# A change to a kernel

A Trainium2 kernel in Tile. Each change is traced through the code before it is run; then its result is given, and at the end why.

## The inputs

From the reference program:

~~~python
D_MODEL = 2048
BATCH = 1
SEQ = 512
DEPTH = 1
N_MIXERS = 3
PLE_DIM = 256
D_FF = 4 * D_MODEL
CHUNK = 64
EPS = 1e-6
GLA_HEADS = 4
GLA_DK = D_MODEL // 2 // GLA_HEADS
GLA_DV = D_MODEL // GLA_HEADS
GLA_GATE_RANK = 16
GLA_GATE_NORM = 16.0
HGRN_EXPAND = 128
HGRN_HEADS = D_MODEL // HGRN_EXPAND
HGRN_DK = HGRN_EXPAND
HGRN_DV = D_MODEL // HGRN_HEADS
SSM_EXPAND = 2
SSM_DINNER = SSM_EXPAND * D_MODEL
SSM_HEADDIM = 64
SSM_HEADS = SSM_DINNER // SSM_HEADDIM
SSM_GROUPS = 8
SSM_STATE = 128
SSM_CONV = 4
SSM_CONV_DIM = SSM_DINNER + 2 * SSM_GROUPS * SSM_STATE
N_GLA = len(range(0, DEPTH, N_MIXERS))
N_HGRN = len(range(1, DEPTH, N_MIXERS))
N_SSM = len(range(2, DEPTH, N_MIXERS))
kernel_name = 'hybrid_gla_hgrn2_mamba2_trunk'
~~~

The reference program's inputs, by name, type and shape:

~~~text
x: float32 [1, 512, 2048]
p: float32 [1, 1, 512, 256]
norm_mix: float32 [1, 2048]
norm_mlp: float32 [1, 2048]
norm_ple: float32 [1, 2048]
norm_final: float32 [2048]
w_up: float32 [1, 2048, 8192]
w_down: float32 [1, 8192, 2048]
w_ple_proj: float32 [1, 256, 2048]
w_ple_gate: float32 [1, 2048, 2048]
gla_w_in: float32 [1, 2048, 6160]
gla_w_gk2: float32 [1, 16, 1024]
gla_b_gk: float32 [1, 1024]
gla_gn: float32 [1, 512]
gla_w_out: float32 [1, 2048, 2048]
hgrn_lb_logits: float32 [1, 2048]
hgrn_w_in: float32 [0, 2048, 8192]
hgrn_gn: float32 [0, 128]
hgrn_w_out: float32 [0, 2048, 2048]
ssm_w_in: float32 [0, 2048, 10304]
ssm_conv_w: float32 [0, 4, 6144]
ssm_conv_b: float32 [0, 6144]
ssm_dt_bias: float32 [0, 64]
ssm_a_log: float32 [0, 64]
ssm_d: float32 [0, 64]
ssm_norm: float32 [0, 4096]
ssm_w_out: float32 [0, 4096, 2048]
~~~

## The kernel

This version passes the check below. Parts that the changes do not touch are left out, as marked.

~~~python
from contextlib import ExitStack
import numpy as np
import concourse.bass as bass
import concourse.tile as tile
from concourse import mybir
from concourse._compat import with_exitstack
F32 = mybir.dt.float32
F32R = mybir.dt.float32r
U8 = mybir.dt.uint8
I32 = mybir.dt.int32
AF = mybir.ActivationFunctionType
ALU = mybir.AluOpType
P = 128
T = 512
D = 2048
DFF = 8192
NK = D // P
NTT = T // P
H = 4
DK = 256
DV = 512
RANK = 16
PLE = 256
EPS = 1e-6
QUARTERS = (16, 4, 1)
REGIONS = ((0, 96), (96, 160), (160, 192))
NKP = NK // 2
HT = T // 2
NG = DFF // 256
SLICES = (3, 3, 3, 3, 4)
PLAIN = (0, 3, 7)
_INS = [
    "x", "p", "norm_mix", "norm_mlp", "norm_ple", "norm_final", "w_up", "w_down",
    "w_ple_proj", "w_ple_gate", "gla_w_in", "gla_w_gk2", "gla_b_gk", "gla_gn", "gla_w_out",
]
def shape_constants():
    ident = np.eye(P, dtype=np.float32)
    restart = np.ones((P, T), np.float32)
    restart[:, ::P] = 0.0
    s = np.arange(P)[:, None]
    masks = []
    for h in QUARTERS:
        m = np.zeros((P, 2, 192), np.float32)
        for i, (a, b) in enumerate(REGIONS):
            blk = np.arange(b - a) // ((3 - i) * h)
            m[:, :, a:b] = ((s // (4 * h) == blk) & (s % (4 * h) // h == i))[:, None, :]
        masks.append(m.reshape(P, -1))
    masks.append(np.tile(np.eye(P, dtype=np.float32), (1, NTT)))
    return ident, restart, np.ascontiguousarray(np.concatenate(masks, axis=1))
@with_exitstack
def trunk_kernel(ctx, tc, a, out):
    nc = tc.nc
    const = ctx.enter_context(tc.tile_pool(name="const", bufs=1))
    wpool = ctx.enter_context(tc.tile_pool(name="wpool", bufs=1))
    spool = ctx.enter_context(tc.tile_pool(name="spool", bufs=34))
    small = ctx.enter_context(tc.tile_pool(name="small", bufs=8))
    scope = ExitStack()
    acon = scope.enter_context(tc.tile_pool(name="acon", bufs=1))
    apool = scope.enter_context(tc.tile_pool(name="apool", bufs=2))
    mm = ctx.enter_context(tc.tile_pool(name="mm", bufs=6, space=bass.MemoryType.PSUM))
    at = ctx.enter_context(tc.tile_pool(name="at", bufs=2, space=bass.MemoryType.PSUM))
    dram = ctx.enter_context(tc.tile_pool(name="dram", bufs=1, space=bass.MemoryType.DRAM))
    def slot(shape, name, dtype=F32):
        return spool.tile(shape, dtype, tag="s", name=name)
    def tiny(shape, name):
        return small.tile(shape, F32, tag="tiny", name=name)
    def bank(name):
        return mm.tile([P, 512], F32, tag="mm", name=name)
    def abank(name):
        return at.tile([P, 512], F32, tag="at", name=name)
    ident = const.tile([P, P], F32, name="ident")
    nc.sync.dma_start(ident, a["c_ident"])
    ones = const.tile([P, P], F32, name="ones")
    nc.vector.memset(ones, 1.0)
    VOFF = {}
    vcols = const.tile([P, 64], F32, name="vcols")
    off = 0
    for n in ("norm_mix", "norm_mlp", "norm_ple", "gla_b_gk", "gla_gn"):
        VOFF[n] = off
        off += a[n].shape[1] // P
    vrows = [const.tile([n, P], F32, name=f"vrows{b}") for b, n in enumerate((16, off - 16))]
    for n in VOFF:
        k = a[n].shape[1] // P
        eng, dst = (nc.scalar, vrows[0]) if n == "norm_mix" else (nc.gpsimd, vrows[1][VOFF[n] - 16:VOFF[n] - 16 + k, :])
        eng.dma_start(dst, a[n].rearrange("o (k p) -> (o k) p", p=P))
    def vec_columns(b):
        n, o = ((16, 0), (off - 16, 16))[b]
        ps = bank(f"ps_vec{b}")
        nc.tensor.transpose(out=ps[:, :n], in_=vrows[b], identity=ident[:n, :n])
        nc.vector.tensor_copy(vcols[:, o:o + n], ps[:, :n])
    def vec(n, k):
        return vcols[:, VOFF[n] + k:VOFF[n] + k + 1]
    restart = acon.tile([P, T], F32, name="restart")
    masks = acon.tile([P, 384 * len(QUARTERS) + T], U8, name="masks")
    att_diag = acon.tile([P, T], F32, name="att_diag")
    warm = bank("ps_warm")
    for _ in range(9):
        nc.tensor.matmul(warm[:, :P], lhsT=ones, rhs=ones, start=True, stop=True)
    xT_d = dram.tile([NK, P, T], F32, name="xT_d")
    gated_d = dram.tile([NK, P, T], F32, name="gated_d")
    h_d = dram.tile([NKP, P, 2, T], F32, name="h_d")
    z_d = dram.tile([NG, P, 2, T], F32, name="z_d")
    wpool.tile([P, 2048], F32, tag="raw", name="raw_size", bufs=3)
    def wtile(shape, tag, name, dtype=F32):
        return wpool.tile(shape, dtype, tag=tag, name=name, bufs={"raw": 3, "whi": 4, "wlo": 4, "ld": 2}[tag])
    def load_w(src, shape, name):
        raw = wtile(shape, "raw", f"raw_{name}")
        nc.sync.dma_start(raw, src)
        hi = wtile(shape, "whi", f"whi_{name}", F32R)
        nc.scalar.copy(hi, raw)
        lo = wtile(shape, "wlo", f"wlo_{name}", F32R)
        nc.vector.tensor_tensor(out=lo, in0=raw, in1=hi.bitcast(F32), op=ALU.subtract)
        return hi, lo
    def w_rows(w, k0, nk, c0, nc_):
        return w[k0 * P:(k0 + nk) * P, c0:c0 + nc_].rearrange("(k p) c -> p k c", p=P)
    def mm3(ps, wa, wb, first, last):
        nc.tensor.matmul(ps, lhsT=wa[0], rhs=wb[0], start=first, stop=False)
        nc.tensor.matmul(ps, lhsT=wa[0], rhs=wb[1], start=False, stop=False)
        nc.tensor.matmul(ps, lhsT=wa[1], rhs=wb[0], start=False, stop=last)
    def hl(t):
        return t[:, 0, :], t[:, 1, :]
    def step(bg):
        if bg is not None:
            next(bg, None)
    def proj_a(w, k0, xs, c0, ncols, evac, bg=None, name="pa"):
        n = len(xs)
        for g in range(ncols // 256):
            pss = [bank(f"ps_{name}{g}_{i}") for i in range(2)]
            for k4 in range(n // 4):
                hi, lo = load_w(w_rows(w, k0 + 4 * k4, 4, c0 + 256 * g, 256), [P, 4, 256], f"{name}{g}_{k4}")
                for kk in range(4):
                    k = 4 * k4 + kk
                    for i in range(2):
                        s = slice(i * P, (i + 1) * P)
                        mm3(pss[i], (hi[:, kk, s], lo[:, kk, s]), hl(xs[k]), k == 0, k == n - 1)
                step(bg)
            for i in range(2):
                evac(2 * g + i, pss[i])
    def proj_b(w, xs, c0, evac, bg=None, name="pb"):
        n = len(xs)
        pss = [bank(f"ps_{name}_{t}") for t in range(NTT)]
        for k2 in range(n // 2):
            hi, lo = load_w(w_rows(w, 2 * k2, 2, c0, 512), [P, 2, 512], f"{name}_{k2}")
            for kk in range(2):
                k = 2 * k2 + kk
                for t in range(NTT):
                    s = slice(t * P, (t + 1) * P)
                    xh, xl = hl(xs[k])
                    mm3(pss[t], (xh[:, s], xl[:, s]), (hi[:, kk, :], lo[:, kk, :]), k == 0, k == n - 1)
            step(bg)
        for t in range(NTT):
            evac(t, pss[t])
    def rstd_of(ssum, n, w, name):
        ms = tiny([P, w], f"ms_{name}")
        nc.vector.tensor_scalar(out=ms, in0=ssum, scalar1=1.0 / n, scalar2=EPS, op0=ALU.mult, op1=ALU.add)
        hb = small.tile([P, w], I32, tag="tiny", name=f"hb_{name}")
        nc.vector.tensor_single_scalar(hb, ms.bitcast(I32), 1, op=ALU.arith_shift_right)
        y = tiny([P, w], f"y0_{name}")
        nc.vector.tensor_scalar(
            out=y.bitcast(I32), in0=hb, scalar1=-1.0, scalar2=float(0x5F3759DF), op0=ALU.mult, op1=ALU.add)
        for i in range(3):
            u = tiny([P, w], f"u{i}_{name}")
            nc.vector.tensor_tensor(out=u, in0=y, in1=y, op=ALU.mult)
            nc.vector.scalar_tensor_tensor(out=u, in0=ms, scalar=-0.5, in1=u, op0=ALU.mult, op1=ALU.mult)
            y2 = tiny([P, w], f"y{i + 1}_{name}")
            nc.vector.scalar_tensor_tensor(out=y2, in0=u, scalar=1.5, in1=y, op0=ALU.add, op1=ALU.mult)
            y = y2
        return y
    def token_sums(sq, name):
        ps = abank(f"ps_ts_{name}")
        for t in range(NTT):
            nc.tensor.matmul(ps[:, t:t + 1], lhsT=sq[:, t * P:(t + 1) * P], rhs=ones[:, :1], start=True, stop=True)
        return ps[:, :NTT]
    def bcast(r, dst, name):
        dg = slot([P, NTT, P], f"dg_{name}")
        nc.vector.tensor_tensor(
            out=dg, in0=ident.unsqueeze(1).broadcast_to([P, NTT, P]),
            in1=r.unsqueeze(2).broadcast_to([P, NTT, P]), op=ALU.mult)
        ps = abank(f"ps_bc_{name}")
        nc.tensor.matmul(ps, lhsT=ones, rhs=dg.rearrange("p a b -> p (a b)"), start=True, stop=True)
        nc.scalar.copy(dst, ps)
    x2 = a["x"].rearrange("o t d -> (o t) d")
    w_in = a["gla_w_in"].rearrange("o k c -> (o k) c")
    rb = const.tile([P, T], F32, name="rb")
    rtok = const.tile([P, NTT], F32, name="rtok")
    rinv = const.tile([P, NTT], F32, name="rinv")
    ssq = const.tile([P, 8, NTT], F32, name="ssq")
    X = [None] * NK
    def load(shape, name):
        return wtile(shape, "ld", name)
    xc = [None] * (NK // 2)
    def x_load(cc):
        xc[cc] = slot([P, NTT, 256], f"x_{cc}")
        nc.sync.dma_start(xc[cc], x2[:, cc * 256:(cc + 1) * 256].rearrange("(j p) c -> p j c", p=P))
    def x_tile(k):
        ps = abank(f"ps_xT{k}")
        for j in range(NTT):
            nc.tensor.transpose(
                out=ps[:, j * P:(j + 1) * P], in_=xc[k // 2][:, j, (k % 2) * P:(k % 2 + 1) * P], identity=ident)
        if k == 0:
            vec_columns(0)
# ... lines 202 to 206 left out
        X[k] = xt
        raw = slot([P, T], f"xr_{k}")
        nc.vector.tensor_copy(raw, ps)
        nc.gpsimd.dma_start(xT_d[k], raw)
    def x_squares(cc):
        junk = slot([P, NTT, 256], f"xsq_{cc}")
        for j in range(NTT):
            nc.scalar.activation(
                out=junk[:, j, :], in_=xc[cc][:, j, :], func=AF.Square, accum_out=ssq[:, cc, j:j + 1])
# ... lines 216 to 220 left out
    def evac_q(h):
        q[h] = slot([P, 2, T], f"q_{h}")
        def f(i, ps):
            nc.vector.scalar_tensor_tensor(
                out=q[h][:, i, :], in0=ps, scalar=DK ** -0.5, in1=rb, op0=ALU.mult, op1=ALU.mult)
        return f
    def evac_k(h):
        k_[h] = slot([P, 2, T], f"k_{h}")
        def f(i, ps):
            nc.vector.tensor_tensor(out=k_[h][:, i, :], in0=ps, in1=rb, op=ALU.mult)
        return f
    ps_lr = bank("ps_lr")
    pss = [bank(f"ps_qk0_{i}") for i in range(4)]
    wqk = [None] * (NK // 4)
    def qk_weights(k4):
        wqk[k4] = [
            load_w(w_rows(w_in, 4 * k4, 4, 1024 * b, 256), [P, 4, 256], f"qk0_{b}_{k4}") for b in range(2)]
    def low_rank(k):
        wt = ws[k // 8][:, k % 8, :]
        if k:
            nc.tensor.matmul(ps_lr[:96, :], lhsT=wt[:, :96], rhs=X[k][:, 1, :], start=False, stop=False)
        nc.tensor.matmul(ps_lr, lhsT=wt, rhs=X[k][:, 0, :], start=k == 0, stop=k == NK - 1)
        if not k:
            nc.tensor.matmul(ps_lr[:96, :], lhsT=wt[:, :96], rhs=X[k][:, 1, :], start=False, stop=False)
    x_load(0)
    x_tile(0)
# ... lines 247 to 251 left out
    for k in range(NK):
        if k % 4 == 1 and k < NK - 3:
            qk_weights(k // 4 + 1)
        for i in range(4):
            hi, lo = wqk[k // 4][i // 2]
            s = slice((i % 2) * P, (i % 2 + 1) * P)
            mm3(pss[i], (hi[:, k % 4, s], lo[:, k % 4, s]), hl(X[k]), k == 0, k == NK - 1)
        if k == 0:
            vec_columns(1)
# ... lines 261 to 263 left out
            for b in range(2):
# ... lines 265 to 268 left out
                for o in (0, 32, 64):
                    nc.scalar.copy(t[:, :, o:o + RANK], src)
                nc.vector.tensor_tensor(out=t[:, :, 96:96 + RANK], in0=src, in1=t[:, :, 0:RANK].bitcast(F32), op=ALU.subtract)
                ws.append(t)
        if k > 1:
            low_rank(k - 2)
        for _ in range(2):
            if ready < NK:
                if ready % 2 == 0 and ready // 2 + 1 < NK // 2:
                    x_load(ready // 2 + 1)
                x_tile(ready)
# ... lines 280 to 282 left out
        if k == 2:
            w2_raw = slot([P, 1024], "w2_raw")
            nc.gpsimd.memset(w2_raw, 0.0)
            for b in (0, 32, 64, 96):
                nc.gpsimd.dma_start(w2_raw[b:b + RANK, :], a["gla_w_gk2"].rearrange("o r c -> (o r) c"))
            W2 = slot([P, 1024], "W2", F32R)
            nc.scalar.copy(W2, w2_raw)
            nc.vector.tensor_tensor(out=W2[64:96, :], in0=w2_raw[64:96, :], in1=W2[64:96, :].bitcast(F32), op=ALU.subtract)
            nc.gpsimd.dma_start(restart, a["c_restart"])
            nc.gpsimd.memset(att_diag, 0.0)
            nm = a["c_masks"].shape[1]
            for o in range(0, nm, 1024):
                w = min(1024, nm - o)
                mf = slot([P, w], f"mask_f{o}")
                nc.gpsimd.dma_start(mf, a["c_masks"][:, o:o + w])
                nc.gpsimd.tensor_copy(masks[:, o:o + w], mf)
        if k == NK - 4:
            ssum = tiny([P, NTT], "ssum_x")
# ... lines 301 to 311 left out
    L = slot([P, T], "L", F32R)
    nc.scalar.copy(L, lrs)
    nc.vector.tensor_tensor(out=L[32:64, :], in0=lrs[32:64, :], in1=L[32:64, :].bitcast(F32), op=ALU.subtract)
    for i in range(2):
        fq(i, pss[i])
    for i in range(2):
        fk(i, pss[2 + i])
    def decay(h):
        yield
        av = slot([P, 2, T], f"za_{h}")
        mn = slot([P, 2, T], f"zm_{h}")
        for d in range(2):
            f = 2 * h + d
            ps = bank(f"ps_z{h}_{d}")
            nc.tensor.matmul(ps, lhsT=W2[:, f * P:(f + 1) * P], rhs=L, start=True, stop=True)
            nc.scalar.activation(out=av[:, d, :], in_=ps, func=AF.Abs, bias=vec("gla_b_gk", f))
            nc.vector.tensor_scalar(
# ... lines 329 to 339 left out
    AH = [None] * 3
    def scores(h):
# ... lines 342 to 354 left out
        yield
        ps = abank(f"ps_l64_{h}")
        for j in range(NTT):
            for d in range(2):
                nc.tensor.matmul(
                    ps[:64, j * 64:(j + 1) * 64], lhsT=e2[:, 0, d * NTT + j], rhs=e2[:, 1, d * NTT + j],
                    start=d == 0, stop=d == 1)
        def put64():
            nc.vector.tensor_copy(
                att_diag.rearrange("p (j t) -> p j t", t=P)[:64, :, 64:],
                ps[:64, :256].rearrange("p (j t) -> p j t", t=64))
        def make(n):
# ... lines 367 to 378 left out
            qt = apool.tile([P, 2, NTT, 192], F32, tag="qt", name=f"qt_{h}_{n}")
            def region(i):
                a, b = REGIONS[i]
                return qt.rearrange("p d j x -> p (d j) x")[:, :, a:b].rearrange(
                    "p g (b f t) -> p g b f t", f=3 - i, t=n)
            def later(x, i):
                return x.rearrange("p d (g b f t) -> p (d g) b f t", g=NTT, f=4, t=n)[:, :, :, i + 1:, :]
# ... lines 386 to 393 left out
        def use(n, kt, qt):
            pss = [abank(f"ps_l{n}_{h}_{b}") for b in range(2)]
            for j in range(NTT):
                for d in range(2):
                    nc.tensor.matmul(
                        pss[j // 2][:, (j % 2) * 192:(j % 2 + 1) * 192], lhsT=kt[:, d, j * P:(j + 1) * P],
                        rhs=qt[:, d, j, :], start=d == 0, stop=d == 1)
            return pss
        def put(n, pss):
            m0 = 384 * QUARTERS.index(n)
            for b in range(2):
                for i, (x, y) in enumerate(REGIONS):
                    def cut(t):
                        return t.rearrange("p (g x) -> p g x", g=2)[:, :, x:y].rearrange(
                            "p g (b f t) -> p g b f t", f=3 - i, t=n)
                    nc.vector.copy_predicated(
                        out=att_diag[:, b * 256:(b + 1) * 256].rearrange(
                            "p (g b f t) -> p g b f t", g=2, f=4, t=n)[:, :, :, i + 1:, :],
                        mask=cut(masks[:, m0:m0 + 384]), data=cut(pss[b][:, :384]))
        made = make(QUARTERS[0])
        yield
        put64()
        yield
        for x, n in enumerate(QUARTERS):
            pss = use(n, *made)
            yield
            put(n, pss)
            if x < 2:
                made = make(QUARTERS[x + 1])
# ... lines 423 to 426 left out
        yield
        psd = abank(f"ps_diag_{h}")
        nc.tensor.matmul(psd, lhsT=ones, rhs=pr[:, 0, :], start=True, stop=True)
        eq = slot([P, 2, T], f"eq_{h}")
# ... lines 431 to 445 left out
        def off(dst, sj, t0, nt):
            for d in range(2):
                nc.tensor.matmul(
                    dst, lhsT=ek[:, d, sj * P:(sj + 1) * P], rhs=eq[:, d, t0 * P:(t0 + nt) * P],
                    start=d == 0, stop=d == 1)
# ... lines 451 to 464 left out
        for j, srcs in parts:
            AH[j] = slot([P, 2, T - j * P], f"AH_{h}_{j}", F32R)
            for s, o in srcs:
                w = s.shape[1]
                nc.scalar.copy(AH[j][:, 0, o:o + w], s)
                nc.vector.tensor_tensor(
                    out=AH[j][:, 1, o:o + w], in0=s, in1=AH[j][:, 0, o:o + w].bitcast(F32), op=ALU.subtract)
        yield
    G = [None] * H
    def evac_v(h):
        v[h] = [None] * NTT
        def f(t, ps):
            r = rtok[:, t:t + 1]
            if t == NTT - 1:
                vt = slot([P, DV], f"v_{h}_{t}")
                nc.scalar.activation(out=vt, in_=ps, func=AF.Copy, scale=r)
            else:
                vt = slot([P, 2, DV], f"v_{h}_{t}", F32R)
                nc.scalar.activation(out=vt[:, 0, :], in_=ps, func=AF.Copy, scale=r)
                nc.vector.scalar_tensor_tensor(
                    out=vt[:, 1, :], in0=ps, scalar=r, in1=vt[:, 0, :].bitcast(F32), op0=ALU.mult, op1=ALU.subtract)
            v[h][t] = vt
# ... lines 487 to 489 left out
        def f(i, ps):
            g = G[h][i // 2]
            nc.vector.tensor_tensor(out=g[:, i % 2, :], in0=ps, in1=rb, op=ALU.mult)
            if i % 2:
                sg = slot([P, 2, T], f"sg_{h}_{i // 2}")
                nc.scalar.activation(out=sg, in_=g, func=AF.Sigmoid)
                for b in range(2):
                    nc.vector.scalar_tensor_tensor(
                        out=g[:, b, :], in0=sg[:, b, :], scalar=vec("gla_gn", i - 1 + b), in1=g[:, b, :],
                        op0=ALU.mult, op1=ALU.mult)
        return f
    GH = [None] * NK
    def load_gated(i):
        raw = slot([P, T], f"gr_{i}")
        nc.gpsimd.dma_start(raw, gated_d[i])
        split_gated(i, raw)
    def split_gated(i, src):
        t = slot([P, 2, T], f"GH_{i}", F32R)
        nc.scalar.copy(t[:, 0, :], src)
        nc.vector.tensor_tensor(out=t[:, 1, :], in0=src, in1=t[:, 0, :].bitcast(F32), op=ALU.subtract)
        GH[i] = t
    def outputs(h):
        acc = slot([P, T], f"oacc_{h}")
        ys = [slot([P, 2, T], f"y_{h}_{b}") for b in range(2)]
        for i in range(4):
            ps = bank(f"ps_o{h}_{i}")
            s = slice(i * P, (i + 1) * P)
            for j in range(3):
                mm3(ps[:, j * P:], (v[h][j][:, 0, s], v[h][j][:, 1, s]), hl(AH[j]), j == 0, False)
            nc.tensor.matmul(ps[:, 3 * P:], lhsT=v[h][3][:, s], rhs=att_diag[:, 3 * P:], start=False, stop=True)
            if i == 0:
                nc.scalar.activation(out=acc, in_=ps, func=AF.Square)
            else:
                sq = slot([P, T], f"osq_{h}_{i}")
                nc.scalar.activation(out=sq, in_=ps, func=AF.Square)
# ... lines 525 to 532 left out
        for i in range(4):
            y = ys[i // 2][:, i % 2, :]
            nc.vector.tensor_tensor(out=y, in0=y, in1=ro, op=ALU.mult)
            if h < H - 1:
                nc.gpsimd.dma_start(gated_d[4 * h + i], y)
            else:
                split_gated(4 * h + i, y)
        yield
    def chain(*gens):
        for g in gens:
            if g is not None:
                yield from g
    def drain(g):
        for _ in g:
            pass
    for h in range(H):
        if h:
# ... lines 550 to 553 left out
            bg = scores(h)
        else:
            bg = chain(decay(h), scores(h))
        proj_b(w_in, X, 2048 + 512 * h, evac_v(h), bg, f"v{h}")
# ... lines 558 to 565 left out
    mpool = ctx.enter_context(tc.tile_pool(name="mpool", bufs=1))
    def spare_tile(shape, name):
        return mpool.tile(shape, F32, tag="d", name=name)
    def temp(name):
        return spare_tile([P, T], name)
    def wide(name):
        return mpool.tile([P, 8, HT], F32, tag="w", name=name)
    acc2 = mpool.tile([P, T], F32, tag="acc2", name="acc2")
    def add_squares(src, name, first):
        if first:
            nc.scalar.activation(out=acc2, in_=src, func=AF.Square)
        else:
            sq = temp(f"sq_{name}")
            nc.scalar.activation(out=sq, in_=src, func=AF.Square)
            nc.vector.tensor_tensor(out=acc2, in0=acc2, in1=sq, op=ALU.add)
    S3, S1, R2, R4, A11, A12, A22 = range(7)
    spare = {}
    def operand_slots(kp, name):
        sums_ = [slot([P, 4, HT], f"{name}S{p}_{kp}", F32R) for p in range(2)]
        if kp % 2 == 0:
            b_ = [slot([P, 4, HT], f"{name}A{p}_{kp}", F32R) for p in range(2)]
            spare[name] = b_
            runs = [[(0, 3, b_[p][:, 0:3, :])] for p in range(2)]
        else:
            e = slot([P, 4, HT], f"{name}A_{kp}", F32R)
            b_ = spare[name]
# ... lines 592 to 597 left out
    def operands(kp, u, d, name):
# ... lines 599 to 602 left out
        nc.vector.tensor_tensor(out=d[:, 3, :], in0=ub[:, 2, :], in1=d[:, 2, :], op=ALU.subtract)
        nc.scalar.copy(sums_[0], d)
        nc.vector.tensor_tensor(out=sums_[1], in0=d, in1=sums_[0].bitcast(F32), op=ALU.subtract)
        for (o, n, hi), (_, _, lo) in zip(*runs):
            for first, m, blk in ((0, 1, 0), (1, 1, 2), (2, 1, 3)) if n < 3 else ((0, 1, 0), (1, 2, 2)):
                if not o <= first < o + n:
                    continue
                src = ub[:, blk:blk + m, :]
                f = first - o
                nc.scalar.copy(hi[:, f:f + m, :], src)
                nc.vector.tensor_tensor(
                    out=lo[:, f:f + m, :], in0=src, in1=hi[:, f:f + m, :].bitcast(F32), op=ALU.subtract)
        return ops
    late = {}
    XOPS = [None] * NKP
    def evac_out(i, ps):
        kp = i // 2
        if i % 2 == 0:
            late["x"] = load([P, 2, T], f"xres_{kp}")
            nc.gpsimd.dma_start(late["x"], xT_d[i:i + 2].rearrange("k p t -> p k t"))
            if kp == 5:
                late["s"] = wtile([P, 2, 2, T], "raw", "u_late")
            if kp in (5, 6):
                late["u"] = late["s"][:, kp - 5, :, :]
            else:
                late["w"] = wide(f"u_{kp}")
                late["u"] = late["w"][:, 0:4, :].rearrange("p (a h) t -> p a (h t)", a=2)
# ... lines 630 to 635 left out
        if i % 2:
            nc.gpsimd.dma_start(h_d[kp], late["x"])
            if kp < 5:
                XOPS[kp] = operands(kp, late["u"], late["w"][:, 4:8, :], "X")
# ... lines 640 to 643 left out
    f2 = mpool.tile([P, T], F32, tag="f2", name="f2")
    g2 = mpool.tile([P, T], F32, tag="g2", name="g2")
    def rest_of_scale():
        ssum = token_sums(acc2, "mlp")
        ms = tiny([P, NTT], "ms2")
        nc.vector.tensor_scalar(out=ms, in0=ssum, scalar1=1.0 / D, scalar2=EPS, op0=ALU.mult, op1=ALU.add)
        r = rstd_of(ssum, D, NTT, "mlp")
        f = tiny([P, NTT], "f")
        nc.vector.tensor_tensor(out=f, in0=r, in1=rinv, op=ALU.mult)
        ft = tiny([P, NTT], "ft")
        nc.vector.tensor_tensor(out=ft, in0=f, in1=f, op=ALU.mult)
        bcast(ft, f2, "f2")
        gi_ = tiny([P, NTT], "gi")
        nc.vector.tensor_tensor(out=gi_, in0=ms, in1=r, op=ALU.mult)
        nc.vector.tensor_tensor(out=gi_, in0=gi_, in1=rtok, op=ALU.mult)
        gt = tiny([P, NTT], "gt")
        nc.vector.tensor_tensor(out=gt, in0=gi_, in1=gi_, op=ALU.mult)
        bcast(gt, g2, "g2")
# ... lines 662 to 664 left out
    PRODUCTS = ((A11, B11), (R2, T2), (S3, T3), (S1, T1), (A12, B21), (R4, B22), (A22, T4))
    BANK = ((0, 0), (0, 1), (1, 0), (1, 1), (2, 0), (2, 1), (3, 0))
    def group_banks(g, name):
        out_ = []
        for b in range(4):
            pool, tag = (at, "at") if g % 2 and b > 1 else (mm, "mm")
            out_.append(pool.tile([P, 2, HT], F32, tag=tag, name=f"ps_{name}_{b}"))
        return out_
    def chunk_sums(w, k4, g, name):
        raw = wtile([P, 2, 8, P], "raw", f"raw_{name}")
        rows = raw.rearrange("p q (k b n) c -> p (q k) b (n c)", k=2, b=2)
        nc.sync.dma_start(rows[:, :, 0, :], w_rows(w, 4 * k4, 4, 256 * g, 256))
        tc.keep_in_program_order(nc.vector.tensor_tensor(
            out=raw[:, :, 2:4, :], in0=raw[:, :, 1:5:3, :], in1=raw[:, :, 0:1, :].broadcast_to([P, 2, 2, P]),
            op=ALU.add))
        nc.vector.tensor_tensor(out=raw[:, :, 6, :], in0=raw[:, :, 2, :], in1=raw[:, :, 4, :], op=ALU.add)
        nc.vector.tensor_tensor(out=raw[:, :, 7, :], in0=raw[:, :, 6, :], in1=raw[:, :, 5, :], op=ALU.add)
        return raw
    def chunk(ps, raw, k4, xops, first, last, name):
        for q_ in range(2):
            hi = wtile([P, 8, P], "whi", f"whi_{name}_{q_}", F32R)
            nc.scalar.copy(hi[:, 1:8, :], raw[:, q_, 1:8, :])
            lo = wtile([P, 8, P], "wlo", f"wlo_{name}_{q_}", F32R)
            nc.vector.tensor_tensor(
                out=lo[:, 1:8, :], in0=raw[:, q_, 1:8, :], in1=hi[:, 1:8, :].bitcast(F32), op=ALU.subtract)
            for n, (xa, wb) in enumerate(PRODUCTS):
                b, half = BANK[n]
                xh, xl = xops[2 * k4 + q_][xa]
                dst = ps[b][:, half, :]
                nc.tensor.matmul(
                    dst, lhsT=hi[:, wb, :], rhs=xh, start=first and q_ == 0 and half == 0, stop=False)
                nc.tensor.matmul(dst, lhsT=hi[:, wb, :], rhs=xl, start=False, stop=False)
                nc.tensor.matmul(
                    dst, lhsT=lo[:, wb, :], rhs=xh, start=False, stop=last and q_ == 1 and (b == 3 or half == 1))
    def combine(ps, name):
        e = wide(f"e_{name}")
        nc.scalar.copy(e[:, 4, :], ps[0][:, 0, :])
        nc.vector.tensor_tensor(out=e[:, 7, :], in0=ps[0][:, 1, :], in1=e[:, 4, :], op=ALU.subtract)
        nc.vector.tensor_tensor(out=e[:, 6, :], in0=e[:, 7, :], in1=ps[1][:, 0, :], op=ALU.subtract)
        nc.vector.tensor_tensor(
            out=e[:, 3:6:2, :], in0=ps[1][:, 1:2, :].broadcast_to([P, 2, HT]), in1=e[:, 6:8, :], op=ALU.add)
        nc.vector.tensor_tensor(out=e[:, 0:3:2, :], in0=ps[2], in1=e[:, 4:6, :], op=ALU.add)
        nc.vector.tensor_tensor(out=e[:, 1, :], in0=ps[3][:, 0, :], in1=e[:, 6, :], op=ALU.subtract)
        return e[:, 0:4, :].rearrange("p (f h) t -> p f (h t)", f=2)
    def hidden(g, ps):
        z = combine(ps, f"up{g}")
        nc.scalar.activation(out=z, in_=z, func=AF.Relu)
        nc.scalar.activation(out=z, in_=z, func=AF.Square)
        for f in range(2):
            nc.gpsimd.dma_start(z_d[g, :, f, :], z[:, 1 - f, :])
    def residual_in(s_, g):
        hs = load([P, 2, T], f"h_{s_}_{g}")
        nc.gpsimd.dma_start(hs, h_d[g])
        if s_ == 0:
            nc.vector.tensor_tensor(out=hs, in0=hs, in1=g2.unsqueeze(1).broadcast_to([P, 2, T]), op=ALU.mult)
        return hs
    def residual_out(s_, g, hs):
        if s_ == len(SLICES) - 1:
            nc.vector.tensor_tensor(out=hs, in0=hs, in1=f2.unsqueeze(1).broadcast_to([P, 2, T]), op=ALU.mult)
        nc.gpsimd.dma_start(h_d[g], hs)
    def add_slice(s_, g, ps):
        z = combine(ps, f"dn{s_}_{g}")
        hs = residual_in(s_, g)
        for f in range(2):
            nc.vector.tensor_tensor(out=hs[:, f, :], in0=hs[:, f, :], in1=z[:, 1 - f, :], op=ALU.add)
        residual_out(s_, g, hs)
    ZOPS = [None] * NG
    ZH = [None] * (2 * NG)
    def hidden_operands(kp, u, d):
        ub = u.rearrange("p k (h t) -> p (k h) t", h=2)
        uh, ul, dh, dl = (slot([P, 4, HT], f"Z{n}_{kp}", F32R) for n in ("h", "l", "dh", "dl"))
        nc.scalar.copy(uh, ub)
        nc.vector.tensor_tensor(out=d[:, 0:2, :], in0=ub[:, 0:2, :], in1=ub[:, 1:4:2, :], op=ALU.subtract)
        nc.vector.tensor_tensor(out=d[:, 2, :], in0=ub[:, 0, :], in1=d[:, 1, :], op=ALU.subtract)
        nc.vector.tensor_tensor(out=d[:, 3, :], in0=ub[:, 2, :], in1=d[:, 2, :], op=ALU.subtract)
        nc.scalar.copy(dh, d)
        nc.vector.tensor_tensor(out=ul, in0=ub, in1=uh.bitcast(F32), op=ALU.subtract)
        nc.vector.tensor_tensor(out=dl, in0=d, in1=dh.bitcast(F32), op=ALU.subtract)
        ZOPS[kp] = [(dh[:, o, :], dl[:, o, :]) for o in range(4)] + [(uh[:, o, :], ul[:, o, :]) for o in (0, 2, 3)]
        for k in range(2):
            ZH[2 * kp + k] = [t[:, 2 * k:2 * k + 2, :].rearrange("p h t -> p (h t)") for t in (uh, ul)]
    def plain_chunk(ps, k4, g, first, last, name):
        hi, lo = load_w(w_rows(w_dn, 4 * k4, 4, 256 * g, 256), [P, 4, 256], name)
        for kk in range(4):
            for i in range(2):
                s = slice(i * P, (i + 1) * P)
                mm3(ps[i], (hi[:, kk, s], lo[:, kk, s]), ZH[4 * k4 + kk], first and kk == 0, last and kk == 3)
    def add_plain(s_, g, ps):
        hs = residual_in(s_, g)
        for i in range(2):
            nc.vector.tensor_tensor(out=hs[:, i, :], in0=hs[:, i, :], in1=ps[i], op=ALU.add)
        residual_out(s_, g, hs)
    built = [0]
    def build(kc):
        for kp in (2 * kc, 2 * kc + 1):
            u = load([P, 2, T], f"z_{kp}")
            nc.gpsimd.dma_start(u, z_d[kp])
            d = spare_tile([P, 4, HT], f"zd_{kp}")
            hidden_operands(kp, u, d)
    def build_to(n):
        while built[0] < min(n, NG // 2):
            build(built[0])
            built[0] += 1
    todo = []
    def flush():
        while todo:
            todo.pop(0)()
    work = []
    for g in range(NG):
        for k4 in range(NK // 4):
            work.append((0, g, k4, k4 == 0, k4 == NK // 4 - 1))
    c0 = 0
    for s_, nc_ in enumerate(SLICES):
        for g in range(NKP):
            for j in range(nc_):
                work.append((1 + s_, g, c0 + j, j == 0, j == nc_ - 1))
        c0 += nc_
    def raw_of(n):
        if n >= len(work):
            return None
        stage, g, k4, _, _ = work[n]
        if stage == 0:
            return chunk_sums(w_up, k4, g, f"up{g}_{k4}")
        if g not in PLAIN:
            return chunk_sums(w_dn, k4, g, f"dn{g}_{k4}")
    raw_next = raw_of(0)
    ps = None
    for n, (stage, g, k4, first, last) in enumerate(work):
        raw, raw_next = raw_next, raw_of(n + 1)
        s_ = stage - 1
        if stage == 0:
            name = f"up{g}"
            if first:
                ps = group_banks(g, name)
            chunk(ps, raw, k4, XOPS, first, last, f"{name}_{k4}")
            if g == 0 and k4 == 2:
                rest_of_scale()
        else:
            end = sum(SLICES[:stage])
            if g == 0:
                build_to(k4 + 1)
            name = f"d{s_}_{g}"
            if g in PLAIN:
                if first:
                    ps = [bank(f"ps_{name}_{i}") for i in range(2)]
                plain_chunk(ps, k4, g, first, last, f"{name}_{k4}")
            else:
                if first:
                    ps = group_banks(g not in (1, 5), name)
                chunk(ps, raw, k4, ZOPS, first, last, f"{name}_{k4}")
            if g == 2 and last:
                build_to(end + 1)
        if todo and not first:
            flush()
        if last:
            if stage == 0:
                todo.append(lambda g=g, ps=ps: hidden(g, ps))
            else:
                todo.append(lambda s_=s_, g=g, ps=ps: (add_plain if g in PLAIN else add_slice)(s_, g, ps))
    flush()
    turn = [0]
    def temp(name):
        turn[0] += 1
        return spare_tile([P, T], name) if turn[0] % 2 else mpool.tile([P, T], F32, tag="w", name=name)
    U = [None] * NK
    h1 = [None] * NKP
    r3 = const.tile([P, NTT], F32, name="r3")
    acc2 = mpool.tile([P, T], F32, tag="acc2", name="acc3")
    def h_of(i):
        return h1[i // 2][:, i % 2, :]
    def residual(kp):
        h1[kp] = slot([P, 2, T], f"hf_{kp}")
        nc.gpsimd.dma_start(h1[kp], h_d[kp])
        for i in (2 * kp, 2 * kp + 1):
            t = slot([P, 2, T], f"U_{i}", F32R)
            nc.scalar.activation(out=t[:, 0, :], in_=h_of(i), func=AF.Copy, scale=vec("norm_ple", i))
            nc.vector.scalar_tensor_tensor(
                out=t[:, 1, :], in0=h_of(i), scalar=vec("norm_ple", i), in1=t[:, 0, :].bitcast(F32),
                op0=ALU.mult, op1=ALU.subtract)
            U[i] = t
            if i == 0:
                nc.scalar.activation(out=acc2, in_=h_of(i), func=AF.Square)
            else:
                sq = temp(f"sq_ple_{i}")
                nc.scalar.activation(out=sq, in_=h_of(i), func=AF.Square)
                nc.vector.tensor_tensor(out=acc2, in0=acc2, in1=sq, op=ALU.add)
    p_raw = slot([P, NTT, PLE], "p_raw")
    nc.gpsimd.dma_start(p_raw, a["p"].rearrange("l o (j p) c -> p (l o j) c", p=P))
    PT = []
    for k in range(PLE // P):
        ps = abank(f"ps_pT{k}")
        for j in range(NTT):
            nc.tensor.transpose(out=ps[:, j * P:(j + 1) * P], in_=p_raw[:, j, k * P:(k + 1) * P], identity=ident)
        t = slot([P, 2, T], f"PT_{k}", F32R)
        nc.scalar.copy(t[:, 0, :], ps)
        nc.vector.tensor_tensor(out=t[:, 1, :], in0=ps, in1=t[:, 0, :].bitcast(F32), op=ALU.subtract)
        PT.append(t)
    nf = [slot([P, 1024], f"nf_{b}") for b in range(2)]
    for b in range(2):
        nc.gpsimd.dma_start(
            nf[b], a["norm_final"][b * 1024:(b + 1) * 1024].rearrange("(o d) -> o d", o=1).broadcast_to([P, 1024]))
    w_pp = a["w_ple_proj"].rearrange("o k c -> (o k) c")
    w_pg = a["w_ple_gate"].rearrange("o k c -> (o k) c")
    hn = [[slot([P, 1024], f"hn_{t}_{b}") for b in range(2)] for t in range(NTT)]
    ssf = const.tile([P, NTT, 5], F32, name="ssf")
    GROUPS = ((0, 512), (512, 512), (1024, 512), (1536, 256), (1792, 256))
    def embed_weights(c0, w, gi):
        raw = load([P, 2, w], f"raw_wp{gi}")
        nc.sync.dma_start(raw, w_rows(w_pp, 0, 2, c0, w))
        hi = slot([P, 2, w], f"wph{gi}", F32R)
        nc.scalar.copy(hi, raw)
        lo = slot([P, 2, w], f"wpl{gi}", F32R)
        nc.vector.tensor_tensor(out=lo, in0=raw, in1=hi.bitcast(F32), op=ALU.subtract)
        return hi, lo
    def embed(t, gi, wp):
        c0, w = GROUPS[gi]
        ts_ = slice(t * P, (t + 1) * P)
        pp = abank(f"ps_ple{t}_{gi}")
        ph = abank(f"ps_h{t}_{gi}") if w == 512 else pp[:, w:]
        for k in range(2):
            mm3(pp[:, :w], (PT[k][:, 0, ts_], PT[k][:, 1, ts_]), (wp[0][:, k, :], wp[1][:, k, :]), k == 0, k == 1)
        for j in range(w // P):
            nc.tensor.transpose(out=ph[:, j * P:(j + 1) * P], in_=h_of(c0 // P + j)[:, ts_], identity=ident)
        return pp[:, :w], ph[:, :w]
    def finish(t, gi, psg, pp, ph):
        c0, w = GROUPS[gi]
        sg = temp(f"gate{t}_{gi}")
        nc.scalar.activation(out=sg[:, :w], in_=psg[:, :w], func=AF.Sigmoid, scale=r3[:, t:t + 1])
        nc.vector.tensor_tensor(out=sg[:, :w], in0=sg[:, :w], in1=pp, op=ALU.mult)
        d = hn[t][c0 // 1024][:, c0 % 1024:c0 % 1024 + w]
        nc.vector.tensor_tensor(out=d, in0=sg[:, :w], in1=ph, op=ALU.add)
        nc.scalar.activation(out=sg[:, :w], in_=d, func=AF.Square, accum_out=ssf[:, t, gi:gi + 1])
        nc.vector.tensor_tensor(out=d, in0=d, in1=nf[c0 // 1024][:, c0 % 1024:c0 % 1024 + w], op=ALU.mult)
    for gi, (c0, w) in enumerate(GROUPS):
        nk = 1024 // w
        wp = embed_weights(c0, w, gi)
        if gi < len(GROUPS) - 1:
            pss = [bank(f"ps_g{gi}_{t}") for t in range(NTT)]
            for kb in range(NK // nk):
                if gi == 0:
                    residual(kb)
                hi, lo = load_w(w_rows(w_pg, nk * kb, nk, c0, w), [P, nk, w], f"wg{gi}_{kb}")
                for kk in range(nk):
                    k = nk * kb + kk
                    for t in range(NTT):
                        s = slice(t * P, (t + 1) * P)
                        mm3(pss[t][:, :w], (U[k][:, 0, s], U[k][:, 1, s]), (hi[:, kk, :], lo[:, kk, :]),
                            k == 0, k == NK - 1)
            if gi == 0:
                nc.vector.tensor_copy(r3, rstd_of(token_sums(acc2, "ple"), D, NTT, "ple"))
            for t in range(NTT):
                finish(t, gi, pss[t], *embed(t, gi, wp))
        else:
            wl = [load_w(w_rows(w_pg, nk * kb, nk, c0, w), [P, nk, w], f"wg{gi}_{kb}") for kb in range(NK // nk)]
            for t in range(NTT):
                s = slice(t * P, (t + 1) * P)
                pp, ph = embed(t, gi, wp)
                ps = bank(f"ps_g{gi}_{t}")
                for k in range(NK):
                    hi, lo = wl[k // nk]
                    mm3(ps[:, :w], (U[k][:, 0, s], U[k][:, 1, s]), (hi[:, k % nk, :], lo[:, k % nk, :]),
                        k == 0, k == NK - 1)
                finish(t, gi, ps, pp, ph)
                ssum = tiny([P, 1], f"ssf_{t}")
                nc.vector.tensor_reduce(out=ssum, in_=ssf[:, t:t + 1, :], axis=mybir.AxisListType.X, op=ALU.add)
                r = rstd_of(ssum, D, 1, f"f{t}")
                for b in range(4):
                    d = hn[t][b // 2][:, (b % 2) * 512:(b % 2 + 1) * 512]
                    if b % 2:
                        nc.scalar.activation(out=d, in_=d, func=AF.Copy, scale=r)
                    else:
                        nc.vector.tensor_scalar_mul(d, d, r)
                    nc.sync.dma_start(out[t * P:(t + 1) * P, b * 512:(b + 1) * 512], d)
def kernel(**inputs):
    import concourse.bacc as _bacc
    import concourse.tile as _tile
    from concourse.bass_utils import run_bass_kernel_spmd as _run
    nc = _bacc.Bacc("TRN2", target_bir_lowering=False, num_devices=1, dynamic_dma_scratch_size=1024)
    arrays, aps = {}, {}
    def give(name, arr):
        arr = np.ascontiguousarray(arr)
        arrays[f"in_{name}"] = arr
        aps[name] = nc.dram_tensor(
            f"in_{name}", arr.shape, mybir.dt.from_np(arr.dtype), kind="ExternalInput").ap()
    for name in _INS:
        give(name, inputs[name])
    for name, arr in zip(("c_ident", "c_restart", "c_masks"), shape_constants()):
        give(name, arr)
    out = nc.dram_tensor("out_0", (T, D), F32, kind="ExternalOutput").ap()
    with _tile.TileContext(nc) as tc:
        trunk_kernel(tc, aps, out)
    r = _run(nc, [arrays], core_ids=[0])
    return r.results[0]["out_0"].reshape(1, T, D)
~~~

## The check

Each version is built for the chip and then run in the instruction-level simulator with its race detector on. The run must end, and the outputs must be finite and agree with the reference within bounds. A version can fail by a data race, a semaphore race, a deadlock, NaN or inf, wrong values, a read of memory that it has not written, or a refusal by the build. The simulator fills memory that was never written with NaN and refuses most reads of bytes that still belong to an earlier tile. Tile gives a tile its slot at its first write; tiles of one tag take their slots in the order in which the code first writes them, while other ready work may be reordered; a deadlock over slots is found when the kernel is built. The race detector takes semaphore waits and drains, with what follows from them, as order. Queue order serves between TensorE's matmuls and transposes, except in the row-tile case below; on another engine it does not order a compute instruction's write after an earlier compute instruction's read, whatever the distance. It also counts as data races, when nothing orders them, two engines on one PSUM bank and 32-partition quadrant, reads included; two matmuls from different row tiles of one tiling mode into one bank and quadrant; and two Pool instructions in which different Q7 cores both read or both write the same 16 partitions, the cores being counted from each operand's start partition. A wait on an engine's compute instruction covers its earlier compute instructions. Most reads of SBUF or PSUM bytes last written under another tensor's name are refused, padding included.

## Change 1, to the kernel above

~~~diff
--- before.py
+++ after.py
@@ -27,7 +27,7 @@
 NKP = NK // 2
 HT = T // 2
 NG = DFF // 256
-SLICES = (3, 3, 3, 3, 4)
+SLICES = (4, 3, 3, 3, 3)
 PLAIN = (0, 3, 7)
 _INS = [
     "x", "p", "norm_mix", "norm_mlp", "norm_ple", "norm_final", "w_up", "w_down",
@@ -100,6 +100,7 @@
     gated_d = dram.tile([NK, P, T], F32, name="gated_d")
     h_d = dram.tile([NKP, P, 2, T], F32, name="h_d")
     z_d = dram.tile([NG, P, 2, T], F32, name="z_d")
+    pp_d = dram.tile([NTT, P, D], F32, name="pp_d")
     wpool.tile([P, 2048], F32, tag="raw", name="raw_size", bufs=3)
     def wtile(shape, tag, name, dtype=F32):
         return wpool.tile(shape, dtype, tag=tag, name=name, bufs={"raw": 3, "whi": 4, "wlo": 4, "ld": 2}[tag])
@@ -769,6 +770,32 @@
     def flush():
         while todo:
             todo.pop(0)()
+    w_pp = a["w_ple_proj"].rearrange("o k c -> (o k) c")
+    PT = []
+    def embedding():
+        p_raw = slot([P, NTT, PLE], "p_raw")
+        nc.gpsimd.dma_start(p_raw, a["p"].rearrange("l o (j p) c -> p (l o j) c", p=P))
+        for k in range(PLE // P):
+            ps = bank(f"ps_pT{k}")
+            for j in range(NTT):
+                nc.tensor.transpose(
+                    out=ps[:, j * P:(j + 1) * P], in_=p_raw[:, j, k * P:(k + 1) * P], identity=ident)
+            t = slot([P, 2, T], f"PT_{k}", F32R)
+            nc.scalar.copy(t[:, 0, :], ps)
+            nc.vector.tensor_tensor(out=t[:, 1, :], in0=ps, in1=t[:, 0, :].bitcast(F32), op=ALU.subtract)
+            PT.append(t)
+    def project_embedding(gi):
+        hi, lo = load_w(w_rows(w_pp, 0, 2, 512 * gi, 512), [P, 2, 512], f"wp{gi}")
+        for t2 in range(NTT // 2):
+            o = load([P, 2, 512], f"pp_{gi}_{t2}")
+            for t in range(2):
+                ts_ = slice((2 * t2 + t) * P, (2 * t2 + t + 1) * P)
+                ps = bank(f"ps_ple{gi}_{t2}_{t}")
+                for k in range(2):
+                    mm3(ps, (PT[k][:, 0, ts_], PT[k][:, 1, ts_]), (hi[:, k, :], lo[:, k, :]), k == 0, k == 1)
+                nc.scalar.copy(o[:, t, :], ps)
+            nc.gpsimd.dma_start(
+                pp_d[2 * t2:2 * t2 + 2, :, 512 * gi:512 * gi + 512].rearrange("t p c -> p t c"), o)
     work = []
     for g in range(NG):
         for k4 in range(NK // 4):
@@ -799,8 +826,14 @@
             chunk(ps, raw, k4, XOPS, first, last, f"{name}_{k4}")
             if g == 0 and k4 == 2:
                 rest_of_scale()
+            if g == NG - 1 and k4 == 0:
+                embedding()
         else:
             end = sum(SLICES[:stage])
+            if s_ == 0 and g == 0 and first:
+                for i in range(4):
+                    build_to(i // 2 + 1)
+                    project_embedding(i)
             if g == 0:
                 build_to(k4 + 1)
             name = f"d{s_}_{g}"
@@ -848,44 +881,23 @@
                 sq = temp(f"sq_ple_{i}")
                 nc.scalar.activation(out=sq, in_=h_of(i), func=AF.Square)
                 nc.vector.tensor_tensor(out=acc2, in0=acc2, in1=sq, op=ALU.add)
-    p_raw = slot([P, NTT, PLE], "p_raw")
-    nc.gpsimd.dma_start(p_raw, a["p"].rearrange("l o (j p) c -> p (l o j) c", p=P))
-    PT = []
-    for k in range(PLE // P):
-        ps = abank(f"ps_pT{k}")
-        for j in range(NTT):
-            nc.tensor.transpose(out=ps[:, j * P:(j + 1) * P], in_=p_raw[:, j, k * P:(k + 1) * P], identity=ident)
-        t = slot([P, 2, T], f"PT_{k}", F32R)
-        nc.scalar.copy(t[:, 0, :], ps)
-        nc.vector.tensor_tensor(out=t[:, 1, :], in0=ps, in1=t[:, 0, :].bitcast(F32), op=ALU.subtract)
-        PT.append(t)
     nf = [slot([P, 1024], f"nf_{b}") for b in range(2)]
     for b in range(2):
         nc.gpsimd.dma_start(
             nf[b], a["norm_final"][b * 1024:(b + 1) * 1024].rearrange("(o d) -> o d", o=1).broadcast_to([P, 1024]))
-    w_pp = a["w_ple_proj"].rearrange("o k c -> (o k) c")
     w_pg = a["w_ple_gate"].rearrange("o k c -> (o k) c")
     hn = [[slot([P, 1024], f"hn_{t}_{b}") for b in range(2)] for t in range(NTT)]
     ssf = const.tile([P, NTT, 5], F32, name="ssf")
     GROUPS = ((0, 512), (512, 512), (1024, 512), (1536, 256), (1792, 256))
-    def embed_weights(c0, w, gi):
-        raw = load([P, 2, w], f"raw_wp{gi}")
-        nc.sync.dma_start(raw, w_rows(w_pp, 0, 2, c0, w))
-        hi = slot([P, 2, w], f"wph{gi}", F32R)
-        nc.scalar.copy(hi, raw)
-        lo = slot([P, 2, w], f"wpl{gi}", F32R)
-        nc.vector.tensor_tensor(out=lo, in0=raw, in1=hi.bitcast(F32), op=ALU.subtract)
-        return hi, lo
-    def embed(t, gi, wp):
+    def embed(t, gi):
         c0, w = GROUPS[gi]
         ts_ = slice(t * P, (t + 1) * P)
-        pp = abank(f"ps_ple{t}_{gi}")
-        ph = abank(f"ps_h{t}_{gi}") if w == 512 else pp[:, w:]
-        for k in range(2):
-            mm3(pp[:, :w], (PT[k][:, 0, ts_], PT[k][:, 1, ts_]), (wp[0][:, k, :], wp[1][:, k, :]), k == 0, k == 1)
+        pp = load([P, w], f"ppr{t}_{gi}")
+        tc.keep_in_program_order(nc.gpsimd.dma_start(pp, pp_d[t, :, c0:c0 + w]))
+        ph = abank(f"ps_h{t}_{gi}")
         for j in range(w // P):
             nc.tensor.transpose(out=ph[:, j * P:(j + 1) * P], in_=h_of(c0 // P + j)[:, ts_], identity=ident)
-        return pp[:, :w], ph[:, :w]
+        return pp, ph[:, :w]
     def finish(t, gi, psg, pp, ph):
         c0, w = GROUPS[gi]
         sg = temp(f"gate{t}_{gi}")
@@ -897,7 +909,6 @@
         nc.vector.tensor_tensor(out=d, in0=d, in1=nf[c0 // 1024][:, c0 % 1024:c0 % 1024 + w], op=ALU.mult)
     for gi, (c0, w) in enumerate(GROUPS):
         nk = 1024 // w
-        wp = embed_weights(c0, w, gi)
         if gi < len(GROUPS) - 1:
             pss = [bank(f"ps_g{gi}_{t}") for t in range(NTT)]
             for kb in range(NK // nk):
@@ -913,12 +924,12 @@
             if gi == 0:
                 nc.vector.tensor_copy(r3, rstd_of(token_sums(acc2, "ple"), D, NTT, "ple"))
             for t in range(NTT):
-                finish(t, gi, pss[t], *embed(t, gi, wp))
+                finish(t, gi, pss[t], *embed(t, gi))
         else:
             wl = [load_w(w_rows(w_pg, nk * kb, nk, c0, w), [P, nk, w], f"wg{gi}_{kb}") for kb in range(NK // nk)]
             for t in range(NTT):
                 s = slice(t * P, (t + 1) * P)
-                pp, ph = embed(t, gi, wp)
+                pp, ph = embed(t, gi)
                 ps = bank(f"ps_g{gi}_{t}")
                 for k in range(NK):
                     hi, lo = wl[k // nk]
~~~

### Trace

1. Hunks in order.
 - `SLICES` goes from (3,3,3,3,4) to (4,3,3,3,3). This drives `work`, `end` and the `build_to` calls, hence tags "s" (34 slots), "ld" (2) and "d" (1).
 - `pp_d` is added, DRAM [4, P, 2048].
 - `embedding()` and `project_embedding(gi)` are added. They use tag "s" for `p_raw` and `PT_k`, tag "mm" for banks, tags "raw"/"whi"/"wlo" through `load_w`, tag "ld" for `o`, and write `pp_d`.
 - The work loop calls `embedding()` at g == 31, k4 == 0 of stage 0. It calls `project_embedding(0..3)` and `build_to(1..2)` at the first item of stage 1.
 - The tail loses the old `p_raw`, `PT`, `w_pp` and `embed_weights`. `embed` now loads `pp` (tag "ld") from `pp_d`, and `ph` always has its own "at" bank.
 - The call sites drop `wp`.

2. Work list. The slices sum to 16 = NG // 2, so all hidden chunks are covered once. Stage 1 uses chunks 0..3 and `end` = 4. Stage 2 uses 4..6 and `end` = 7, then 10, 13 and 16. `last` and `first` follow nc_ correctly, and `residual_in` at s_ == 0 and `residual_out` at s_ == 4 keep their meaning. The arithmetic is unaffected by the regrouping.

3. Slots of one chunk. `build(kc)` runs kp = 2kc and 2kc+1. `hidden_operands` takes `uh, ul, dh, dl = (slot([P, 4, HT], ...) ...)`, four "s" slots per kp, so eight per chunk. Each is 4·256·4 = 4096 bytes. Four chunks take 32 of 34 slots.

4. Embedding placement, banks. At g = 31, k4 = 0, `hidden(30)` is still in `todo`, because `if todo and not first` has not flushed it.
 - g = 30 holds 4 "mm" banks (`g % 2` is 0). g = 31 holds 2 "mm" and 2 "at". All six "mm" banks are in use when `bank("ps_pT0")` is asked for.
 - Question: does ps_pT0 wait for ever? It needs a bank of g = 30, released by `combine(ps, "up30")`, which is written later in the code.
 - That combine needs tag "w", free after `hidden(29)`, and no "mm" or "s" tile. It is ready work that may pass the waiting transposes. The g = 31 matmuls at k4 = 1 use banks already given. The wait ends with combine's reads of `ps[0]`.

5. Embedding placement, slots. `operand_slots` is partly left out. Its printed part gives 2 sums per kp (16), 2 more for each even kp (8) and one `e` for each odd kp (4), 28 in all. `p_raw` and two `PT` make 31 of 34. No blockage shows in the printed lines.

6. First item of stage 1. i = 0: `build_to(1)` takes 8 slots as the X operands retire after the last up matmul. i = 2: `build_to(2)` takes 8 more. The `PT` tiles retire after `project_embedding(3)`.
 - "ld" is taken in code order z_0, z_1, pp_0_0, pp_0_1, pp_1_0, and so on. Each u is released by its own operands, and each `o` by its store.
 - `hidden(31)` is still pending with 2 "mm" and 2 "at". Four "mm" remain, the projection banks rotate through them, and g = 0 needs two. `bank` tiles of the projection are released by `nc.scalar.copy(o[:, t, :], ps)`. This place goes through.

7. Rest of g = 0 in stage 1. `if g == 0: build_to(k4 + 1)` for k4 = 0..3 reaches built = 4, which is 32 slots (step 3). Two slots are left. g = 0, 1 and 2 run on these chunks.

8. g = 2, k4 = 3, last. `if g == 2 and last: build_to(end + 1)` is `build_to(5)`, so `build(4)` with kp = 8 and 9 wants 8 slots while 2 are free.
 - Under the old value `end` was 3: 24 + 8 = 32, which fitted. The four-chunk slice stood last, where `min(n, NG // 2)` stopped a further build.
 - Question: can the missing slots appear? The tiles of chunks 0..3 are read by `ZOPS` at g = 4, 5, 6 and by `ZH` at g = 3 and 7 of the same stage. uh and ul are freed only after g = 7, dh and dl after g = 6.
 - So a wait until g = 6 is needed. It is harmless only if g = 3..6 can finish while `build(4)` waits.

9. What `build(4)` holds meanwhile.
 - u `z_8` takes one "ld" slot by `u = load([P, 2, T], ...)`. uh_8 and dh_8 are the first two "s" tiles written (`nc.scalar.copy(uh, ub)`, `nc.scalar.copy(dh, d)`) and take the last two slots.
 - `nc.vector.tensor_tensor(out=ul, in0=ub, ...)` is the first write of ul_8 and finds no slot. It still reads z_8, so z_8 keeps its "ld" slot.
 - `z_9` takes the second "ld" slot. Its readers write uh_9, the `d` tile and ul_9, and the copy to uh_9 waits behind ul_8 in tag order. "ld" has 2 slots: both are held.

10. What g = 2..6 need. `add_slice(0, 2)` is appended to `todo` after the build, and flushed at g = 3, k4 = 1.
 - Its `combine` takes the single "w" tile, then `residual_in` calls `load([P, 2, T], "h_0_2")`. Tiles of one tag are first written in code order, so this comes after z_8 and z_9 and finds no "ld" slot. The "w" tile stays held by `z[:, 1 - f, :]`, read in the add.
 - `add_plain(0, 3)` also waits for `hs` in "ld", so the two "mm" banks of g = 3 stay held.
 - g = 4: `group_banks(True, ...)` gives 2 "mm" and 2 "at". Its `combine` needs "w" and waits, so these banks stay held. "mm" is at 4 of 6.
 - g = 5: `group_banks(False, ...)` wants 4 "mm" with 2 free, so its matmuls in ps[2] and ps[3] cannot begin. g = 6 comes behind it in "mm" order, and g = 7 too.

11. The cycle: ul_8 waits for a slot of chunks 0..3; those wait for the matmuls of g = 5..7; they wait for banks held by g = 3 and g = 4; those wait for `hs` and "w"; `hs` waits for an "ld" slot held by z_8; z_8 waits for ul_8. Reordering does not open it, since each tag is served in code order. Any lingering "s" tile would only make it tighter.

12. Remaining places. `pp_d` columns: gi 0..3 write 512·gi for all four t, covering 2048, and the reads at c0 of 1536 and 1792 with w = 256 fall inside them. `pp` is SBUF and `ph` PSUM, so `finish` has at most one PSUM tensor input per Vector instruction, which the Trainium skill's PSUM page requires. `ph` for w = 256 uses its own "at" bank. `r3` and `ssf` are untouched. `PT` copies go from PSUM to SBUF on ScalarE and VectorE, both legal.

13. Weighing. The one fault found is the circular wait over "s", "ld", "w" and "mm" caused by `build_to(5)` in a four-chunk slice. It holds on every schedule and is found when the kernel is built, before any value is computed. The forecast is a deadlock.

Verdict before the run: it deadlocks (chance of passing: 4 in 100).

### Result

The version deadlocked.

~~~text
DeadlockException: Deadlock detected!
Tile h_0_2_14356 (needed by I-14357, InstDMACopy from kernel.py::718) is waiting for a slot of tag 'ld' of pool 'wpool' (bufs=2); all of that tag's slots are held by z_8_14259, z_9_14273.
Tile Zl_8_14263 (needed by I-14271, InstTensorTensor from kernel.py::742) is waiting for a slot of tag 's' of pool 'spool' (bufs=34); all of that tag's slots are held by Zdh_0_13384, Zdh_1_13398, Zdh_2_13496, Zdh_3_13510, Zdh_4_13681, Zdh_5_13695, Zdh_6_13744, Zdh_7_13758, Zdh_8_14264, Zdl_0_13385, Zdl_1_13399, Zdl_2_13497, Zdl_3_13511, Zdl_4_13682, Zdl_5_13696, Zdl_6_13745, Zdl_7_13759, Zh_0_13382, Zh_1_13396, Zh_2_13494, Zh_3_13508, Zh_4_13679, Zh_5_13693, Zh_6_13742, Zh_7_13756, Zh_8_14262, Zl_0_13383, Zl_1_13397, Zl_2_13495, Zl_3_13509, Zl_4_13680, Zl_5_13694, Zl_6_13743, Zl_7_13757.
Tile zd_9_14275 (needed by I-14281, InstTensorTensor from kernel.py::738) is waiting for a slot of tag 'd' of pool 'mpool' (bufs=1); all of that tag's slots are held by zd_8_14261.
Tile raw_dn5_2_14716 (needed by I-14717, InstDMACopy from kernel.py::677) is waiting for a slot of tag 'raw' of pool 'wpool' (bufs=3); all of that tag's slots are held by raw_dn4_3_14547, raw_dn5_0_14602, raw_dn5_1_14657.
If the tiles on a line above must be live at the same time, raise bufs= for their tag or give some of them another tag.
  line 965, in kernel: with _tile.TileContext(nc) as tc:
~~~

## Trying a fix

Step 8 found it. Zh_0 to Zh_7, with Zl and Zdh/Zdl, hold 32 of the 34 's' slots; Zh_8 and Zdh_8 hold the rest. Zl_8 therefore waits, z_8 and z_9 keep 'ld', and h_0_2 waits behind them. The early build must not follow a four-chunk slice.

~~~diff
--- before.py
+++ after.py
@@ -846,5 +846,5 @@
                     ps = group_banks(g not in (1, 5), name)
                 chunk(ps, raw, k4, ZOPS, first, last, f"{name}_{k4}")
-            if g == 2 and last:
+            if g == 2 and last and SLICES[s_] < 4:
                 build_to(end + 1)
         if todo and not first:
~~~

Chunk 4 is now built at g = 0 of stage 2, after the g = 7 matmuls that release chunks 0 to 3 are written with banks of their own. h_0_6 precedes z_8, and h_0_7 may follow it. Three-chunk slices hold 24 + 8 = 32 's' slots with the early build. The risk is the tail, which no run has reached: order of the pp loads over two 'ld' slots, and its 's' tiles. Since both rotate by their printed readers, passing is likely. Chance of passing: 85 in 100.

The patched version passed the check.

The run confirms that the four-chunk slice fits once `if g == 2 and last and SLICES[s_] < 4:` skips its early build, and that the changed tail passes as well. It was not run on a chip. The patch cures the fault: the demand for a fifth live chunk is gone. It gives up the early build of chunk 4 during stage 1, while the new `SLICES` and the embedding hunks stay.

## Why change 1 failed

An early build adds eight slots to those of the slice still in use, and 8 · (chunks + 1) slots fit in the 34 of tag 's' for three chunks (32) but not for four (40). A wait for the missing slots would be harmless if the groups that free them could still finish. Here it is not, since the half-finished build keeps both 'ld' slots, which the pending residual loads need. It comes from the four `slot` calls in `hidden_operands`, run for two kp per chunk, and from `bufs=34`. Before the change only three-chunk slices built ahead; the four-chunk slice stood last, where `min(n, NG // 2)` left nothing to build.

On a chip. The build stops while the instructions are being ordered, so no program exists and nothing reaches a chip.

The trace in hindsight. The forecast was right, and by the real cause. Steps 8 and 9 decided it: no room for the early chunk, and a half-finished build that keeps both 'ld' slots. The message also confirms the blocked load of step 10. The later links of steps 10 and 11, over 'w' and 'mm', which step 13 repeats, are not confirmed: the message lists no wait on either tag, but one on 'raw'. It also speaks against part of step 10. raw_dn4_3 is still held, so the last weights of g = 4 had not all been split and its matmuls were not finished; its `combine` was therefore not yet waiting for 'w' alone. The trace did not foresee the stop over 'raw', nor that zd_9 waits for the single 'd' slot, which zd_8 holds. Step 5 rested on the partly left-out `operand_slots`. The patched version keeps the embedding hunks and passes, which settles the doubts of steps 4 to 6 and 12.

To carry over. When slice sizes are reordered in a kernel that prefetches the next chunk, recount for each slice the slots of its chunks plus the prefetched one against `bufs`. Where they do not fit, ask whether the waiting prefetch holds a slot of another tag that the work freeing its slots needs. Also check whether the largest slice had been safe only because it stood last.
